# A change to a kernel

A Trainium2 kernel in Tile. Each change is traced through the code before it is run; then its result is given, and at the end why.

## The inputs

From the reference program:

~~~python
D_MODEL = 1024
BATCH = 1
SEQ = 512
DEPTH = 2
N_MIXERS = 2
N_NSA_LAYERS = (DEPTH + 1) // 2
N_RG_LAYERS = DEPTH // 2
EPS = 1e-6
NSA_HEADS = 16
NSA_GROUPS = 4
NSA_HPG = NSA_HEADS // NSA_GROUPS
HEAD_DIM = 64
CMP_STRIDE = 16
CMP_BLOCK = 2 * CMP_STRIDE
CMP_HIDDEN = 256
SEL_BLOCK = 64
SEL_TOP_N = 8
WINDOW = 512
Q_BLOCK = 128
N_BRANCH = 3
Q_DIM = NSA_HEADS * HEAD_DIM
KV_DIM = NSA_GROUPS * HEAD_DIM
NSA_IN = Q_DIM + 6 * KV_DIM + N_BRANCH * NSA_HEADS
RNN_WIDTH = 1408
RNN_BLOCKS = 16
RNN_BLOCK_W = RNN_WIDTH // RNN_BLOCKS
CONV_WIDTH = 4
RG_C = 8.0
FFN_HIDDEN = ((8 * D_MODEL // 3 + 255) // 256) * 256
kernel_name = "hybrid_nsa_rglru_block"
_drawn_inputs = setup_inputs
def setup_inputs(seed: int = 0) -> dict:
    key = jax.random.key(seed)
    ks = jax.random.split(key, 24)
    nrm = lambda k, shape, s: jax.random.normal(k, shape, jnp.float32) * s
    D, NN, NR = D_MODEL, N_NSA_LAYERS, N_RG_LAYERS
    a0 = jax.random.uniform(ks[20], (NR, RNN_WIDTH), jnp.float32, 0.9, 0.999)
    s0 = a0 ** (1.0 / RG_C)
    return {
        "x": nrm(ks[0], (BATCH, SEQ, D), 1.0),
        "c": nrm(ks[1], (BATCH, D), 1.0),
        "ada_w": nrm(ks[2], (DEPTH, D, 6 * D), 0.5 * D ** -0.5),
        "ada_b": nrm(ks[3], (DEPTH, 6 * D), 0.02),
        "norm1_g": 1.0 + nrm(ks[4], (DEPTH, D), 0.1),
        "norm2_g": 1.0 + nrm(ks[5], (DEPTH, D), 0.1),
        "nsa_w_in": nrm(ks[6], (NN, D, NSA_IN), D ** -0.5),
        "nsa_w_out": nrm(ks[7], (NN, Q_DIM, D), Q_DIM ** -0.5),
        "nsa_cmp_pos": nrm(ks[8], (NN, 2, CMP_BLOCK, HEAD_DIM), 0.1),
        "nsa_cmp_w1": nrm(ks[9], (NN, 2, CMP_BLOCK * HEAD_DIM, CMP_HIDDEN), (CMP_BLOCK * HEAD_DIM) ** -0.5),
        "nsa_cmp_w2": nrm(ks[10], (NN, 2, CMP_HIDDEN, HEAD_DIM), CMP_HIDDEN ** -0.5),
        "nsa_q_gain": 1.0 + nrm(ks[11], (NN, HEAD_DIM), 0.1),
        "nsa_k_gain": 1.0 + nrm(ks[12], (NN, N_BRANCH, HEAD_DIM), 0.1),
        "rg_w_in": nrm(ks[13], (NR, D, 2 * RNN_WIDTH), D ** -0.5),
        "rg_conv_w": nrm(ks[14], (NR, CONV_WIDTH, RNN_WIDTH), CONV_WIDTH ** -0.5),
        "rg_conv_b": nrm(ks[15], (NR, RNN_WIDTH), 0.02),
        "rg_w_a": nrm(ks[16], (NR, RNN_BLOCKS, RNN_BLOCK_W, RNN_BLOCK_W), RNN_BLOCK_W ** -0.5),
        "rg_b_a": nrm(ks[17], (NR, RNN_BLOCKS, RNN_BLOCK_W), 0.02),
        "rg_w_x": nrm(ks[18], (NR, RNN_BLOCKS, RNN_BLOCK_W, RNN_BLOCK_W), RNN_BLOCK_W ** -0.5),
        "rg_b_x": nrm(ks[19], (NR, RNN_BLOCKS, RNN_BLOCK_W), 0.02),
        "rg_lam": jnp.log(s0) - jnp.log1p(-s0),
        "rg_w_out": nrm(ks[21], (NR, RNN_WIDTH, D), RNN_WIDTH ** -0.5),
        "ffn_w_in": nrm(ks[22], (DEPTH, D, 2 * FFN_HIDDEN), D ** -0.5),
        "ffn_w_out": nrm(ks[23], (DEPTH, FFN_HIDDEN, D), FFN_HIDDEN ** -0.5),
    }
def setup_inputs(seed=0):
    import zlib
    import numpy as np
    out = dict(_drawn_inputs(seed))
    spreads = {}
    factors = {'nsa_cmp_pos': 5.393,
     'nsa_q_gain': 8.0,
     'nsa_k_gain': 8.0,
     'rg_conv_b': 2.905,
     'rg_b_a': 58.665,
     'rg_b_x': 23.326}
    for name, (base, spread) in spreads.items():
        noise = np.random.default_rng([zlib.crc32(name.encode()), seed]).standard_normal(out[name].shape)
        drawn = base * np.exp(spread * noise) if base else spread * noise
        out[name] = __import__('jax').numpy.asarray(drawn.astype(out[name].dtype))
    for name, factor in factors.items():
        out[name] = (out[name] * factor).astype(out[name].dtype)
    return out
~~~

## The kernel

This version passes the check below. Parts that the changes do not touch are left out, as marked.

~~~python
import numpy as np
from contextlib import ExitStack, contextmanager
from functools import partial
import concourse.bass as bass
import concourse.tile as tile
from concourse import mybir
F32 = mybir.dt.float32
F32R = mybir.dt.float32r
BF16 = mybir.dt.bfloat16
AF = mybir.ActivationFunctionType
OP = mybir.AluOpType
AX = mybir.AxisListType.X
PSUM = bass.MemoryType.PSUM
D = 1024
S = 512
KT = D // 128
NT = S // 128
ALL = slice(0, S)
HALVES = (slice(0, S // 2), slice(S // 2, S))
EPS = 1e-6
NEG = -1e30
GROUPS = 4
HPG = 4
HD = 64
NCMP = S // 16 - 1
RW = 1408
RT = RW // 128
BW = 88
FH = 2816
HT = FH // 128
def rg_order():
    order, edge = [], []
    for j in range(RT):
        ch = list(range(128 * j, 128 * j + 128))
        p, q = -(128 * j) % BW, (128 * j + 128) % BW
        edge.append((p, q))
        if j % 2 == 0:
            left, full, right = ch[:p], ch[p:128 - q], ch[128 - q:]
            ch = right + full[:64 - q] + left + full[64 - q:]
        order += ch
    return np.array(order), edge
RG_ORDER, RG_EDGE = rg_order()
def gate_sources(j):
    if j % 2:
        ends = [(j - 1, 0, RG_EDGE[j - 1][1]), (j + 1, 64, RG_EDGE[j + 1][0])]
        (k, r0, n), short = sorted(ends, key=lambda e: -e[2])
        return [[(j, 0, 128)], [(k, r0, -(-n // 32) * 32), short]]
    return [[(k, 0, 128)] for k in (j - 1, j, j + 1) if 0 <= k < RT]
VEC = {}
def _vec_layout():
    o = 0
    for name, n in (("ada_b", 96), ("n1", 16), ("n2", 16), ("cw", 44), ("cb", 11),
                    ("ba", 11), ("bx", 11), ("lam", 11), ("qg", 1), ("kg", 3), ("pos", 32)):
        VEC[name] = o
        o += n
    return o
NVEC = _vec_layout()
def step(name):
    def wrap(f):
        def run(self, *a, **k):
            with self.pri(name):
                return f(self, *a, **k)
        return run
    return wrap
class Split:
    def __init__(self, parts):
        self.parts = parts
    def __getitem__(self, s):
        for c, hi, lo in self.parts:
            if c.start <= s.start and s.stop <= c.stop:
                t = slice(s.start - c.start, s.stop - c.start)
                return hi[:, t], lo[:, t]
        raise IndexError(s)
class Build:
    def __init__(self, ctx, tc, ins, out):
        self.ctx, self.tc, self.nc = ctx, tc, tc.nc
        self.ins, self.out = ins, out
        pool = lambda name, **k: ctx.enter_context(tc.tile_pool(name=name, bufs=1, **k))
        self.const = pool("const")
        self.big = pool("big")
        self.wp = pool("wp")
        self.wk = pool("wk")
        self.ps = pool("ps", space=PSUM)
        self.rot = 0
    hold = None
    per_chunk = 1
    PRIORITY = {
        "ada1": -140, "ada2": -20, "ck": -60, "cmp": -60, "comb": 90, "exp": -170, "fill": -6, "first2": -40,
        "first4": -20, "gates": -60, "gproj": -25, "idle": -40, "krms": -20, "kt": 60, "late": 30, "lo": -300, "max": 20,
        "mod1": -100, "mod2": 40, "mod3": -66, "nsc1": -41, "nsc2": -40, "pres3": -20, "psplit": 10, "pv": 15,
        "q": -9, "qk": -33, "qr": 20, "res": 140, "scale": 60, "scan": -300, "turn": -8, "up": -100, "ws2": -20
    }
    phase = 0
    @contextmanager
    def pri(self, name):
        off = self.PRIORITY.get(f"{name}{self.phase}", self.PRIORITY.get(name, 0))
        self.tc.cur_priority -= off
        yield
        self.tc.cur_priority += off
    SLOTS = {"A": 24, "B": 28, "K": 8, "T": 9}
    KW = 1056
    def slot(self, tag, dt=F32, name=None, w=512):
        t = self.big.tile([128, self.KW if tag == "K" else 512], dt, name=name or f"slot{tag}", tag=tag,
                          bufs=self.SLOTS[tag])
        return t[:, :w]
    def pair(self, dt=F32, name=None):
        t = self.slot("K", dt, name, 1024)
        return t[:, :512], t[:, 512:]
    BANKS = {"mm": 1, "sc": 3, "tr": 3, "pv": 1}
    ROT = ["mm", "sc", "tr", "sc", "tr", "sc", "tr", "pv"]
    TAGS = ["tr", "tr", "tr", "pv", "mm", "sc", "sc", "sc"]
    def bank(self, tag=None):
        if tag is None:
            tag = self.ROT[self.rot % 8]
            self.rot += 1
        return self.ps.tile([128, 512], F32, name="bank_" + tag, tag=tag, bufs=self.BANKS[tag])
    def setup(self):
        nc, c = self.nc, self.const
        row = self.raw(self.ins["c"], D)[:1]
        self.x, self.early = [], []
        for n in range(KT):
            self.x.append(self.slot("A", name="x"))
            nc.sync.dma_start(self.x[n], self.ins["x"][:, n])
            if n >= KT - 2:
                self.early.append(self.raw(self.ins["ada_w"][0, KT * (n - KT + 2)], D, True))
        self.vec = c.tile([128, NVEC], F32, name="vec")
        nc.sync.dma_start(self.vec, self.ins["vec"])
        self.ones = c.tile([128, 128], F32, name="ones")
        nc.vector.memset(self.ones, 1.0)
        self.cond = c.tile([128, D], F32, name="cond")
        b = [self.bank("sc") for _ in range(2)]
        self.idle_bank = self.bank("mm")
        nc.scalar.activation(self.cond[:, 0:1], self.ones[:, 0:1], AF.Silu)
        self.warm(8, self.ones)
        for h in range(2):
            nc.tensor.matmul(b[h], self.ones[:1], row[:, 512 * h:512 * h + 512], start=True, stop=True)
        for h in range(2):
            nc.scalar.activation(self.cond[:, 512 * h:512 * h + 512], b[h], AF.Silu)
        self.mhalf = c.tile([128, 16], F32, name="mhalf")
        nc.vector.memset(self.mhalf, -0.5)
        self.ident = c.tile([128, 128], F32, name="ident")
# ... lines 142 to 144 left out
        self.identb = c.tile([128, 128], BF16, name="identb")
# ... lines 146 to 154 left out
        m = self.mask = c.tile([128, 640], BF16, name="mask")
# ... lines 156 to 160 left out
        self.valid = c.tile([128, 1], F32, name="valid")
        nc.gpsimd.affine_select(self.valid, self.ones[:, 0:1], [[-1, 1]], OP.is_ge, 0.0, base=-31,
                                channel_multiplier=1)
        self.mod = {}
    def warm(self, n, src):
        for _ in range(n):
            self.nc.tensor.matmul(self.idle_bank[:, :128], self.ones, src[:, :128], start=True, stop=True)
    def load_x(self, behind):
        self.x = []
        for n in range(KT):
            self.x.append(self.slot("A", name="x"))
            d = self.nc.sync.dma_start(self.x[n], self.ins["x"][:, n])
            self.after(d.ins, behind.ins.name)
    def v(self, name, i, n=1):
        return self.vec[:, VEC[name] + i:VEC[name] + i + n]
    def raw(self, src, w, wide=False):
        t = self.slot("K", name="adaw", w=1024) if wide else self.wp.tile([128, 1024], F32, name="wraw", bufs=4)
        d = self.nc.sync.dma_start(t[:src.shape[0], :w], src)
        if self.hold is not None:
            self.after(d.ins, self.hold.ins.name)
        return t
    def behind(self):
        for l, m, n in self.todo[:self.per_chunk]:
            self.todo.pop(0)
            with self.pri("ada"):
                self.ada(l, m, n, self.behind_on)
    def chunk(self, src, w, how="av"):
        r = self.raw(src, w)
        cut = w // 2 if w == 560 else -(-w // 256) * 128
        parts = []
        for c in (slice(0, cut), slice(cut, w)):
            n = c.stop - c.start
            hi = self.wp.tile([128, 512], F32R, name="whi", bufs=6)[:, :n]
            lo = self.wp.tile([128, 512], F32R, name="wlo", bufs=6)[:, :n]
            with self.pri("ws"):
                self.split(r[:, c], hi, lo, how)
            parts.append((c, hi, lo))
        self.behind()
        return Split(parts)
    def split(self, full, hi, lo, how="av"):
        nc = self.nc
        if how[0] == "a":
            nc.scalar.activation(hi, full, AF.Copy)
        elif how[0] == "v":
            nc.vector.tensor_copy(hi, full)
        else:
            nc.gpsimd.tensor_scalar(hi, full, 1.0, 1.0, op0=OP.mult, op1=OP.mult)
        e = nc.vector if how[1] == "v" else nc.gpsimd
        e.tensor_tensor(lo, full, hi.bitcast(F32), op=OP.subtract)
    def mm3(self, out, w, x, first, last, **k):
        mm = partial(self.nc.tensor.matmul, **k)
        a = mm(out, w[0], x[0], start=first, stop=False)
        mm(out, w[0], x[1], start=False, stop=False)
        return a, mm(out, w[1], x[0], start=False, stop=last)
    def ada(self, l, m, n, engine, w=None):
        nc = self.nc
        if (l, m) not in self.mod:
            self.mod[l, m] = self.const.tile([128, KT], F32, name=f"mod{l}{m}")
        mod = self.mod[l, m][:, n:n + 1]
        if w is None:
            w = self.raw(self.ins["ada_w"][l, KT * m + n], D)
        done = engine.scalar_tensor_tensor(w, w, 1.0, self.cond, op0=OP.mult, op1=OP.mult, accum_out=mod)
        engine.tensor_tensor(mod, mod, self.v("ada_b", 48 * l + KT * m + n), op=OP.add)
        return done
    def rsqrt(self, v, n):
        r = self.wk.tile([128, 16], F32, name="rs_r", bufs=4)[:, :n]
        self.nc.gpsimd.tensor_tensor(r, v, self.mhalf[:, :n], op=OP.pow)
        return r
    def sq_add(self, n, engine, cs=ALL, apart=(KT - 1,)):
# ... lines 230 to 232 left out
        if n == 0:
            self.sq[cs.start] = [t]
            if cs is ALL:
                self.sq[HALVES[1].start] = [t[:, HALVES[1]]]
        elif n in apart:
            self.sq[cs.start].append(t)
        else:
            s = self.sq[cs.start][-1][:, :cs.stop - cs.start]
            engine.tensor_tensor(s, s, t, op=OP.add)
    @step("nsc")
    def norm_scale(self, cs=ALL, behind=None, warm=None):
        nc = self.nc
        w = cs.stop - cs.start
        nt = w // 128
        R = self.bank()
        p = R[:, w:w + nt] if w < 512 else self.bank()[:, :nt]
        parts = self.sq[cs.start]
        for i, t in enumerate(parts):
            for j in range(nt):
                nc.tensor.matmul(p[:, j:j + 1], t[:, 128 * j:128 * j + 128], self.ones[:, 0:1],
                                 start=i == j == 0, stop=t is parts[-1] and j == nt - 1,
                                 skip_group_check=True)
        v = self.wk.tile([128, NT], F32, name="nv", bufs=2)[:, :nt]
        m = nc.vector.tensor_scalar(v, p, 1.0 / D, EPS, op0=OP.mult, op1=OP.add)
        if behind is not None:
            self.after(m.ins, behind.ins.name)
        r = self.rsqrt(v, nt)
        dg = self.slot("T")[:, :w].rearrange("p (a b) -> p a b", a=nt)
        d = nc.vector.tensor_tensor(dg, self.ident[:, None, :].to_broadcast([128, nt, 128]),
                                    r[:, :, None].to_broadcast([128, nt, 128]), op=OP.mult)
        if warm:
            self.after(d.ins, warm[0].ins.name)
            self.warm(warm[1], parts[-1])
        m = nc.tensor.matmul(R[:, :w], self.ones, dg.rearrange("p a b -> p (a b)"), start=True, stop=True)
        if warm:
            with self.pri("idle"):
                self.warm(warm[2], dg.rearrange("p a b -> p (a b)"))
        return R[:, :w]
    def hh_tile(self, n, R, A, B, cs=ALL, to=None):
        nc = self.nc
        t = self.slot("T")[:, cs]
        d = nc.vector.tensor_tensor(t, self.x[n][:, cs], R, op=OP.mult)
        if n == 0:
            self.first_hh = d
        nc.scalar.activation(t, t, AF.Identity, bias=B[:, n:n + 1], scale=A[:, n:n + 1])
        hi, lo = to or (self.slot("A", F32R, "hh"), self.slot("A", F32R, "hh"))
        self.split(t, hi[:, cs], lo[:, cs])
        return hi, lo
    @step("mod")
    def modulate(self, l, which, cs, R=None):
        if cs.start == 0:
            self.hh = [None] * KT
        if R is None:
            R = self.norm_scale(cs)
        A = self.make_A(l, which)
        for n in range(KT):
            self.hh[n] = self.hh_tile(n, R, A, self.mod[l, 0 if which == 1 else 3], cs, self.hh[n])
    @step("first")
    def first(self, src, ts):
        w = [self.chunk(src[t], 1024) for t in ts]
        p = [self.bank() for _ in w]
        for cs in HALVES:
            for k in range(KT):
                x = [t[:, cs] for t in self.hh[k]]
                for i in range(len(w)):
                    self.mm3(p[i][:, cs], w[i][128 * k:128 * k + 128], x, k == 0, k == KT - 1,
                             skip_group_check=True)
        return p
    def make_A(self, l, which, cols=slice(0, 8)):
        A = self.A.get((l, which))
        if A is None:
            A = self.A[l, which] = self.const.tile([128, 8], F32, name=f"A{l}{which}")
        o = VEC["n1" if which == 1 else "n2"] + 8 * l
        m = 1 if which == 1 else 4
        self.nc.vector.scalar_tensor_tensor(A[:, cols], self.mod[l, m][:, cols], 1.0,
                                            self.vec[:, o:o + 8][:, cols], op0=OP.add, op1=OP.mult)
        return A
    def residual(self, n, psum, gate, cs=ALL):
        x = self.x[n][:, cs]
        self.nc.vector.scalar_tensor_tensor(x, psum[:, cs], gate[:, n:n + 1], x, op0=OP.mult, op1=OP.add)
    def ffn(self, l, last):
        nc = self.nc
        self.behind_on = nc.vector
        if l == 0:
            self.todo += [(0, 5, n) for n in range(KT)] + [(1, m, n) for m in (1, 0, 2, 4, 3, 5) for n in range(KT)]
        src = self.ins["ffn_in"][l]
        early = dict(zip((0, HT, 1), self.first(src, (0, HT, 1))))
        if l == 0:
            self.rg_prepare()
        h = []
        for j in range(HT):
            p = []
            for t in (j, HT + j):
                if t not in early:
                    w = self.chunk(src[t], 1024)
                    early[t] = self.bank()
                    for k in range(KT):
                        self.mm3(early[t], w[128 * k:128 * k + 128], self.hh[k], k == 0, k == KT - 1)
                p.append(early[t])
            g = self.slot("T")
            nc.scalar.activation(g, p[0], AF.Silu)
            nc.vector.tensor_tensor(g, g, p[1], op=OP.mult)
            hi, lo = self.pair(F32R, "h") if j >= HT - 8 else (self.slot("B", F32R, "h"), self.slot("B", F32R, "h"))
            self.split(g, hi, lo)
            h.append((hi, lo))
        self.project_out(self.ins["ffn_out"][l], h, self.mod[l, 5], None if last else (1, 1))
    def project_out(self, src, h, gate, then):
        K = len(h)
        step = 1 if K > 16 else 2
        for n0 in list(range(0, KT - step)) + [KT - step]:
            ns = range(n0, n0 + (step if n0 == KT - step else 1))
            b = [self.bank() for _ in ns]
            w = {}
            for cs in HALVES if len(b) == KT - n0 and then is not None else (ALL,):
                for n, p in zip(ns, b):
                    for k in range(K):
                        if (n, k // 8) not in w:
                            k0 = k - k % 8
                            c = slice(128 * k0, 128 * min(k0 + 8, K))
                            w[n, k // 8] = self.chunk(src[n, :, c], c.stop - c.start)
                        o = 128 * (k % 8)
                        self.mm3(p[:, cs], w[n, k // 8][o:o + 128], [t[:, cs] for t in h[k]],
                                 k == 0, k == K - 1, skip_group_check=True)
                    with self.pri("pres"):
                        self.residual(n, p, gate, cs)
                    if then is None:
                        self.nc.sync.dma_start(self.out[n][:, cs], self.x[n][:, cs])
                    else:
                        self.sq_add(n, self.nc.gpsimd, cs)
                if cs is not ALL and then is not None:
                    if cs.start == 0:
                        while self.todo:
                            self.behind()
                    self.modulate(*then, cs)
    def nsa(self):
        nc, tc = self.nc, self.tc
        for n in range(KT):
            self.sq_add(n, nc.vector, apart=range(1, KT))
        first, last = [self.ada(0, m, 0, nc.vector, self.early[m]) for m in (0, 1)]
        R = self.norm_scale(behind=first, warm=(last, 6, 0))
        with tc.tile_pool(name="nsa", bufs=1) as np_:
            self.np_ = np_
            self.V, self.qs, self.oT, self.cells, self.ends = {}, {}, {}, [], []
            self.gates = np_.tile([128, NT, 48], F32, name="gates")
            self.qg = np_.tile([128, 1], F32, name="qg")
            nc.vector.tensor_scalar(self.qg, self.v("qg", 0), HD ** -0.5, None, op0=OP.mult)
            hh = self.hh = []
            cb = [self.bank(t) for t in self.TAGS[:4]]
            wb = [self.bank(t) for t in self.TAGS[4:]]
            for k in range(KT):
                for m in (0, 1) if k else ():
                    d = self.ada(0, m, k, nc.vector, self.raw(self.ins["ada_w"][0, KT * m + k], D, True))
                    if k == 1:
                        self.after(d.ins, self.first_hh.ins.name)
                A = self.make_A(0, 1, slice(k, k + 1))
                hh.append(self.hh_tile(k, R, A, self.mod[0, 0]))
                w = self.chunk(self.ins["nsa_w1"][k], 1024)
                for t in range(4):
                    s = slice(128 * t, 128 * t + 128)
                    self.mm3(cb[t], w[s], hh[k], k == 0, k == KT - 1)
                for i in range(NT):
                    s = slice(128 * i, 128 * i + 128)
                    self.mm3(wb[i], (hh[k][0][:, s], hh[k][1][:, s]),
                             w[512:1024], k == 0, k == KT - 1)
            self.K = {g: [self.slot("K", F32R, f"K{g}", self.KW) for _ in range(2)] for g in range(GROUPS)}
            self.todo += [(0, m, n) for m in (2, 4, 3) for n in range(KT)]
            self.behind_on = nc.vector
            ct = [self.slot("T", name="ct") for _ in cb]
            for t, b in zip(ct, cb):
                nc.scalar.activation(t, b, AF.Copy)
            wr = self.key_rms([b[:, :256] for b in wb])
            self.values([b[:, 256:] for b in wb], "w")
            s1 = self.sel(1, self.TAGS[:4])
            kn = self.key_norm([b[:, :256] for b in wb], wr)
            self.values([b[:, :256] for b in s1], "s")
            s0 = self.sel(0, self.TAGS[4:])
            self.key_tiles(kn, "w")
# ... lines 410 to 412 left out
            kn2 = self.key_norm([b[:, :256] for b in s0], sr)
            hid.append(self.compress(1, flat[1]))
            self.key_tiles(kn2, "s")
            self.per_chunk = 2
# ... lines 417 to 419 left out
            for g in range(1, GROUPS - 1):
                q.append(self.queries(g, ("pv", "mm") if g % 2 else ("sc", "sc")))
                if g == 1:
                    self.compressed_keys(ck)
                self.query_tiles(g - 1, q[g - 1])
            self.late = {1: lambda: q.append(self.queries(3, ("pv", "mm"))),
                         0: lambda: self.query_tiles(2, q[2]),
                         3: lambda: self.query_tiles(3, q[3])}
# ... lines 428 to 430 left out
    def after(self, later, earlier):
        self.tc.add_manual_dep(later, earlier, mybir.DependencyInfo(
            mybir.DependencyClass.NoSync, mybir.DependencyReason.DATA), reason="order")
    @step("krms")
    def key_rms(self, banks):
        nc = self.nc
        ss = self.wk.tile([128, NT, GROUPS], F32, name="kss")
        for i in range(NT):
            t = self.slot("T")
            nc.scalar.activation(t[:, :256], banks[i], AF.Square)
            nc.vector.tensor_reduce(ss[:, i], t[:, :256].rearrange("p (g d) -> p g d", g=GROUPS),
                                    axis=AX, op=OP.add)
        v = self.wk.tile([128, 16], F32, name="kv", bufs=4)[:, :16]
        nc.vector.tensor_scalar(v, ss.rearrange("p a b -> p (a b)"), 1.0 / HD, EPS,
                                op0=OP.mult, op1=OP.add)
        return self.rsqrt(v, 16).rearrange("p (a b) -> p a b", a=NT)
    def key_norm(self, banks, r):
        nc = self.nc
        kn = []
        for i in range(NT):
            t = self.slot("T", name="kn")
            nc.vector.tensor_tensor(
                t.rearrange("p (g e d) -> p g e d", g=GROUPS, e=2),
                banks[i].rearrange("p (g d) -> p g d", g=GROUPS)[:, :, None, :]
                .to_broadcast([128, GROUPS, 2, HD]),
                r[:, i, :, None, None].to_broadcast([128, GROUPS, 2, HD]), op=OP.mult)
            kn.append(t)
        return kn
    def values(self, banks, br):
        nc = self.nc
        for i in range(NT):
            V = self.V[br, i] = self.slot("B", F32R, "V").rearrange("p (g d) -> p g d", g=GROUPS)
            src = banks[i].rearrange("p (g d) -> p g d", g=GROUPS)
            nc.scalar.activation(V[:, :, 0:HD], src, AF.Copy)
            nc.vector.tensor_tensor(V[:, :, HD:], src, V[:, :, 0:HD].bitcast(F32), op=OP.subtract)
    @step("kt")
    def key_tiles(self, kn, br):
        for g in range(GROUPS):
            p = self.bank("tr")
            for i in range(NT):
                col = 3 - i if br == "w" else i
                self.nc.tensor.transpose(p[:, 128 * col:128 * col + 128],
                                         kn[i][:, 128 * g:128 * g + 128], self.ident)
            self.keys(g, slice(0, 512) if br == "w" else slice(544, 1056), p, 2 if br == "w" else 1)
    def keys(self, g, cols, psum, gi):
        nc = self.nc
        gain = self.v("kg", gi)
        hi, lo = (t[:, cols] for t in self.K[g])
        nc.scalar.activation(hi, psum, AF.Copy, scale=gain)
        nc.vector.scalar_tensor_tensor(lo, psum, gain, hi.bitcast(F32), op0=OP.mult, op1=OP.subtract)
    def blocks(self, kv, ct, engine):
        nc = self.nc
# ... lines 483 to 503 left out
    def compress(self, kv, flat):
# ... lines 505 to 515 left out
        bias = self.wk.tile([128, 2], F32, name="cb", bufs=2)
# ... lines 517 to 521 left out
    def compressed(self, kv, hid):
# ... lines 523 to 530 left out
        if kv == 0:
            ss = self.wk.tile([128, 1], F32, name="css", bufs=1)
            nc.scalar.activation(t[:, :HD], o[:, :HD], AF.Square, accum_out=ss)
            v = self.wk.tile([128, 1], F32, name="cv", bufs=1)
# ... lines 535 to 540 left out
        V = V2[0:32]
        for g in range(GROUPS):
            nc.scalar.activation(t[0:32, HD * g:HD * g + HD], o[32 * g:32 * g + 32, :HD], AF.Copy)
        src = t[0:32, :256].rearrange("p (g d) -> p g d", g=GROUPS)
# ... lines 545 to 547 left out
    def compressed_keys(self, kn):
        p = self.bank("tr")
        self.nc.tensor.transpose(p[:, :128], kn, self.ident)
        for g in range(GROUPS):
            self.keys(g, slice(512, 544), p[:, 32 * g:32 * g + 32], 0)
# ... lines 553 to 567 left out
    def queries(self, g, tags):
        qb = [self.bank(t) for t in tags]
        for k in range(KT):
            if k % 4 == 0:
                w = self.chunk(self.ins["nsa_wq"][g, k // 4], 1024, "av")
            cs = slice(256 * (k % 4), 256 * (k % 4) + 256)
            for i in range(NT):
                s = slice(128 * i, 128 * i + 128)
                self.mm3(qb[i // 2][:, 256 * (i % 2):256 * (i % 2) + 256],
                         (self.hh[k][0][:, s], self.hh[k][1][:, s]), w[cs], k == 0 and i % 2 == 0,
                         k == KT - 1 and i % 2 == 1, skip_group_check=True)
        return [self.query_rms(b) for b in qb]
    @step("qr")
    def query_rms(self, b):
        nc = self.nc
        ss = self.wk.tile([128, 2, HPG], F32, name="qss", bufs=1)
        t = self.slot("T")
        nc.scalar.activation(t, b, AF.Square)
        nc.vector.tensor_reduce(ss, t.rearrange("p (i h d) -> p i h d", i=2, h=HPG), axis=AX, op=OP.add)
        v = self.wk.tile([128, 16], F32, name="kv", bufs=4)[:, :8]
        nc.vector.tensor_scalar(v, ss.rearrange("p a b -> p (a b)"), 1.0 / HD, EPS,
                                op0=OP.mult, op1=OP.add)
        return b, self.rsqrt(v, 8).rearrange("p (a b) -> p a b", a=2)
    def query_norm(self, b, r):
        t = self.slot("T", name="qn")
        self.nc.vector.tensor_tensor(t.rearrange("p (i h d) -> p i h d", i=2, h=HPG),
                                     b.rearrange("p (i h d) -> p i h d", i=2, h=HPG),
                                     r[:, :, :, None].to_broadcast([128, 2, HPG, HD]), op=OP.mult)
        return t
# ... lines 597 to 611 left out
    ORDER = (3, 0, 2, 1)
    ORDER_LAST = (0, 1, 3, 2)
    LEAD = 3
    def items(self):
        for g in range(GROUPS):
            for i in self.ORDER if g < GROUPS - 1 else self.ORDER_LAST:
                parts = [[("c", "s", "w")], [("c", "w"), ("s",)], [("c", "w"), ("s",)], [("c",), ("w",), ("s",)]][i]
                for x, brs in enumerate(parts):
                    yield g, i, brs, x == 0, x == len(parts) - 1
    def attention(self):
# ... lines 622 to 625 left out
        for t, (g, i, brs, first, last) in enumerate(items):
            while ahead < min(t + self.LEAD + 1, len(items)):
                wait = self.room(*items[ahead][1:3])
                if wait is None:
                    break
                P[ahead] = self.softmax(*items[ahead][:3], wait)
# ... lines 632 to 663 left out
        R = self.norm_scale(HALVES[0])
        for _ in self.w_out_last(HALVES[1]):
# ... lines 666 to 681 left out
    def softmax(self, g, i, brs, behind):
        nc, mm = self.nc, self.nc.tensor.matmul
        q = self.qs[g, i]
        L = 128 * (i + 1)
        nb = len(brs)
        nm, sm, r = (self.np_.tile([128, 12], F32, name=x, tag=x, bufs=6)[:, :HPG * nb]
                     .rearrange("p (h b) -> p h b", h=HPG) for x in ("nm", "sm", "rr"))
        P, cell = {}, {}
        pc = self.np_.tile([128, HPG, 32], F32, name="pc", bufs=2) if "c" in brs else None
# ... lines 691 to 760 left out
    def room(self, i, brs):
        cells = (len(brs) - ("c" in brs)) * -(-HPG // (512 // (128 * (i + 1))))
        t = len(self.cells) - 1
        cap = 16 if t < 15 else 12
        held = cells
        while t >= 0 and held + self.cells[t] <= cap:
            held += self.cells[t]
            t -= 1
        if t >= len(self.ends):
            return None
        self.cells.append(cells)
        return t + 1
    def weigh(self, g, i, brs, P, o, first, last):
        nc, mm = self.nc, self.nc.tensor.matmul
        units = []
# ... lines 776 to 800 left out
        self.ends.append(end)
    def w_out(self, part):
        k0, kn = ((0, 4), (4, 2))[part]
        per = 8 // kn
# ... lines 805 to 816 left out
    def w_out_last(self, cs):
        if cs.start == 0:
            self.wl = [self.chunk(self.ins["nsa_wo"][6 + c], 1024) for c in range(2)]
        for n in range(KT):
            if n % 2 == 0:
                yield
            b = self.bank("mm" if cs.start == 0 else None)
            for k in range(2):
                o = 128 * (2 * (n % 4) + k)
                self.mm3(b[:, cs], self.wl[n // 4][o:o + 128], [t[:, cs] for t in self.oT[6 + k]], k == 0, k == 1)
            self.residual(n, b, self.mod[0, 2], cs)
            self.sq_add(n, self.nc.gpsimd, cs)
    def rg_prepare(self):
# ... lines 830 to 849 left out
        self.sp_neg = c.tile([128, RT], F32, name="sp_neg")
        self.sp_pos = c.tile([128, RT], F32, name="sp_pos")
        nc.vector.tensor_scalar(self.sp_neg, e, -8.0, None, op0=OP.mult)
        nc.vector.tensor_scalar(self.sp_pos, e, 8.0, None, op0=OP.mult)
    def rg(self):
        nc, tc = self.nc, self.tc
        src = self.ins["rg_in"]
        early = dict(zip((RT, RT + 1, RT + 2), self.first(src, (RT, RT + 1, RT + 2))))
        def project(t):
            if t in early:
                return early[t]
            w = self.chunk(src[t], 1024)
            b = self.bank()
            for k in range(KT):
                s = slice(128 * k, 128 * k + 128)
                self.mm3(b, w[s], self.hh[k], k == 0, k == KT - 1)
            return b
        u, us, r, iu, vv = {}, {}, {}, {}, {}
        def conv(j):
            b = project(RT + j)
            up = self.slot("T")
            with self.pri("up"):
                nc.scalar.activation(up, b, AF.Copy)
            u[j] = self.slot("B", name="u")
            tap = lambda k: self.v("cw", RT * k + j)
            nc.vector.tensor_scalar(u[j], up, tap(3), self.v("cb", j), op0=OP.mult, op1=OP.add)
            for d in (1, 2, 3):
                nc.vector.scalar_tensor_tensor(u[j][:, d:], up[:, :S - d], tap(3 - d), u[j][:, d:],
                                               op0=OP.mult, op1=OP.add)
            us[j] = self.pair(F32R, "us")
            self.split(u[j], *us[j])
        pos = 0
        def gates(j):
# ... lines 883 to 886 left out
            xs = []
            for src in ks:
                if len(src) == 1:
                    xs.append((128, us[src[0][0]]))
                    continue
                edge = self.pair(F32R, "edge")
                at = 0
                for k, r0, rn in src:
                    for to, full in zip(edge, us[k]):
                        nc.gpsimd.tensor_scalar(to[at:at + rn], full[r0:r0 + rn].bitcast(F32), 1.0, 1.0,
                                                op0=OP.mult, op1=OP.mult)
                    at += rn
                xs.append((at, edge))
            bs = []
            for gt in range(2):
                b = self.bank()
                for x, (rows, u2) in enumerate(xs):
                    s = slice(128 * (gt * n + x), 128 * (gt * n + x) + 128)
                    self.mm3(b, [t[:rows] for t in w[s]], [t[:rows] for t in u2], x == 0, x == n - 1)
                bs.append(b)
            r[j] = self.slot("B", name="r")
            nc.scalar.activation(r[j], bs[0], AF.Sigmoid, bias=self.v("ba", j))
            ig = self.slot("T")
            nc.scalar.activation(ig, bs[1], AF.Sigmoid, bias=self.v("bx", j))
            nc.gpsimd.tensor_tensor(u[j], u[j], ig, op=OP.mult)
            if j < 8 and j % 2 == 0:
                vv[j], vv[j + 1] = self.pair(name="vv")
            elif j >= 8:
                vv[j] = self.slot("B", name="vv")
            return nc.scalar.activation(vv[j], r[j], AF.Tanh, scale=self.sp_pos[:, j:j + 1])
        done = 0
        for j in range(RT):
            conv(j)
            while done < RT and (j == RT - 1 or min(done + 1, RT - 1) < j):
                with self.pri("gates"):
                    end = gates(done)
                done += 1
        with self.pri("gproj"):
            gb = [project(j) for j in range(8)]
        for j in range(RT):
            e = nc.scalar.activation(r[j], r[j], AF.Exp, scale=self.sp_neg[:, j:j + 1])
            self.after(e.ins, end.ins.name)
            t = self.slot("T")
            nc.scalar.activation(t, r[j], AF.Square)
            nc.vector.scalar_tensor_tensor(vv[j], t, 1.0, vv[j], op0=OP.add, op1=OP.mult)
        end = e
        for j in range(RT):
            e = nc.scalar.activation(vv[j], vv[j], AF.Sqrt)
            self.after(e.ins, end.ins.name)
            with self.pri("scan"):
                nc.vector.tensor_tensor(vv[j], vv[j], u[j], op=OP.mult)
                nc.vector.tensor_tensor_scan(vv[j], r[j], vv[j], 0.0, op0=OP.mult, op1=OP.add)
        end = e
        y = []
        for j in range(RT):
            b = gb[j] if j < 8 else project(j)
            g = self.slot("B", name="g")
            e = nc.scalar.activation(g, b, AF.Gelu_apprx_tanh)
            self.after(e.ins, end.ins.name)
            nc.vector.tensor_tensor(g, g, vv[j], op=OP.mult)
            hi = self.slot("B", F32R, "yh")
            lo = self.slot("B", F32R, "yl")
            self.split(g, hi, lo)
            y.append((hi, lo))
        self.project_out(self.ins["rg_out"][0], y, self.mod[1, 2], (1, 2))
    def run(self):
        self.A = {}
        self.todo = []
        self.sq = {}
        self.setup()
        self.nsa()
        self.phase = 2
        self.ffn(0, False)
        self.phase = 3
        self.rg()
        self.phase = 4
        self.ffn(1, True)
def body(tc, ins, out):
    with ExitStack() as ctx:
        Build(ctx, tc, ins, out).run()
def tiles(w):
    K, N = w.shape
    return np.ascontiguousarray(w.reshape(K // 128, 128, N // 128, 128).transpose(2, 1, 0, 3)
                                .reshape(N // 128, 128, K))
def rows(w, per):
    K, N = w.shape
    return np.ascontiguousarray(w.reshape(K // 128 // per, per, 128, N).transpose(0, 2, 1, 3)
                                .reshape(K // 128 // per, 128, per * N))
def cols(v):
    return v.reshape(-1, 128).T
def layout(inp):
    a = {k: np.asarray(v) for k, v in inp.items()}
    o = {}
    o["x"] = np.ascontiguousarray(a["x"][0].T.reshape(KT, 128, S).transpose(1, 0, 2))
    two = lambda t: np.concatenate([t, t], axis=-1)
    pos = a["nsa_cmp_pos"][0].reshape(2, 16, 2, HD).transpose(2, 3, 0, 1).reshape(128, 32)
    o["vec"] = np.ascontiguousarray(np.concatenate([
        cols(a["ada_b"]), cols(a["norm1_g"]), cols(a["norm2_g"]),
        cols(a["rg_conv_w"][0][:, RG_ORDER]), cols(a["rg_conv_b"][0][RG_ORDER]),
        cols(a["rg_b_a"].reshape(RW)[RG_ORDER]), cols(a["rg_b_x"].reshape(RW)[RG_ORDER]),
        cols(a["rg_lam"][0][RG_ORDER]), two(a["nsa_q_gain"]).T, two(a["nsa_k_gain"][0]).T,
        pos], axis=1))
    o["c"] = np.ascontiguousarray(a["c"])
    o["ada_w"] = np.ascontiguousarray(a["ada_w"].transpose(0, 2, 1).reshape(2, 6 * KT, 128, D))
    w = a["nsa_w_in"][0]
    o["nsa_w1"] = rows(np.concatenate([w[:, 1024:1536], w[:, 2048:2560]], axis=1), 1)
    o["nsa_ws"] = np.stack([rows(np.concatenate([w[:, 1536 + 256 * h:1792 + 256 * h],
                                                 w[:, 2560 + 24 * h:2584 + 24 * h]], axis=1), 2)
                            for h in range(2)])
    o["nsa_wq"] = np.stack([rows(w[:, 256 * g:256 * g + 256], 4) for g in range(GROUPS)])
    o["cmp_w1"] = np.stack([rows(a["nsa_cmp_w1"][0, kv], 4) for kv in range(2)])
    o["cmp_w2"] = np.ascontiguousarray(a["nsa_cmp_w2"][0].reshape(2, 2, 128, HD).transpose(2, 0, 1, 3))
    wo = a["nsa_w_out"][0].reshape(8, 128, 8, 128)
    part = lambda k, kn: wo[k:k + kn].reshape(kn, 128, kn, 8 // kn, 128).transpose(2, 1, 3, 0, 4) \
        .reshape(kn, 128, 1024)
    o["nsa_wo"] = np.concatenate([part(0, 4), part(4, 2), part(6, 2)])
    two = np.concatenate([RG_ORDER, RW + RG_ORDER])
    o["rg_in"] = tiles(a["rg_w_in"][0][:, two])
    o["rg_out"] = tiles(a["rg_w_out"][0][RG_ORDER])[None]
    g = []
    big = []
    for name in ("rg_w_a", "rg_w_x"):
        b = np.zeros((RW, RW), a[name].dtype)
        for n in range(RW // BW):
            b[BW * n:BW * n + BW, BW * n:BW * n + BW] = a[name][0, n]
        big.append(b[RG_ORDER][:, RG_ORDER])
    for j in range(RT):
        for b in big:
            for src in gate_sources(j):
                w = np.concatenate([b[128 * k + r0:128 * k + r0 + rn, 128 * j:128 * j + 128] for k, r0, rn in src])
                g.append(np.pad(w, ((0, 128 - len(w)), (0, 0))))
    o["rg_g"] = np.ascontiguousarray(np.concatenate(g, axis=1))
    o["ffn_in"] = np.stack([tiles(a["ffn_w_in"][l]) for l in range(2)])
    o["ffn_out"] = np.stack([tiles(a["ffn_w_out"][l]) for l in range(2)])
    return o
def kernel(**inputs):
    import concourse.bacc as bacc
    from concourse.bass_utils import run_bass_kernel_spmd
    arrays = layout(inputs)
    nc = bacc.Bacc("TRN2", target_bir_lowering=False, num_devices=1)
    ins = {k: nc.dram_tensor(f"in_{k}", v.shape, mybir.dt.from_np(v.dtype), kind="ExternalInput").ap()
           for k, v in arrays.items()}
    out = nc.dram_tensor("out_0", (KT, 128, S), F32, kind="ExternalOutput").ap()
    with tile.TileContext(nc) as tc:
        body(tc, ins, out)
    r = run_bass_kernel_spmd(nc, [{f"in_{k}": v for k, v in arrays.items()}], core_ids=[0])
# ... lines 1033 to 1035 left out
~~~

## The check

Each version is built for the chip and then run in the instruction-level simulator with its race detector on. The run must end, and the outputs must be finite and agree with the reference within bounds. A version can fail by a data race, a semaphore race, a deadlock, NaN or inf, wrong values, a read of memory that it has not written, or a refusal by the build. The simulator fills memory that was never written with NaN and refuses most reads of bytes that still belong to an earlier tile. Tile gives a tile its slot at its first write; tiles of one tag take their slots in the order in which the code first writes them, while other ready work may be reordered; a deadlock over slots is found when the kernel is built.

## Change 1, to the kernel above

~~~diff
--- before.py
+++ after.py
@@ -27,6 +27,7 @@
 RT = RW // 128
 BW = 88
 FH = 2816
+NP = 3
 HT = FH // 128
 def rg_order():
     order, edge = [], []
@@ -287,6 +288,161 @@
         A = self.make_A(l, which)
         for n in range(KT):
             self.hh[n] = self.hh_tile(n, R, A, self.mod[l, 0 if which == 1 else 3], cs, self.hh[n])
+    def both(self, full):
+        out = [self.place(), self.place()]
+        self.split(full, *(t[:, :full.shape[1]] for t in out))
+        return out
+    def place(self):
+        self.placed += 1
+        if self.placed <= 16:
+            return self.slot("A", F32R, "tc")
+        if self.placed % 2:
+            self.wide = self.pair(F32R, "tcw")
+        return self.wide[(self.placed + 1) % 2]
+    @step("mod")
+    def modulate_blocks(self, l, which, cs, R=None):
+        nc = self.nc
+        h = KT // 2
+        lo, hi = slice(0, 256), slice(256, 512)
+        if R is None:
+            R = self.norm_scale(cs)
+        A = self.make_A(l, which)
+        B = self.mod[l, 0 if which == 1 else 3]
+        def part(n, t):
+            nc.vector.tensor_tensor(t, self.x[n][:, cs], R, op=OP.mult)
+            nc.scalar.activation(t, t, AF.Identity, bias=B[:, n:n + 1], scale=A[:, n:n + 1])
+        def sub(out, a, b):
+            nc.vector.tensor_tensor(out, a, b, op=OP.subtract)
+        if cs.start == 0:
+            self.placed = 0
+            self.right = {}
+            self.b1 = [self.slot("B", name="b1") for _ in range(h)]
+            for k, t in enumerate(self.b1):
+                part(k, t[:, lo])
+                part(k + h, t[:, hi])
+                p = self.both(t)
+                self.right[1, k] = [x[:, lo] for x in p]
+                self.right[2, k] = [x[:, hi] for x in p]
+            return
+        b1, b2 = self.b1, [self.slot("T", name="b2") for _ in range(h)]
+        tt = [self.slot("B", name="t12") for _ in range(h)]
+        halves = []
+        for k in range(h):
+            part(k, b2[k][:, lo])
+            sub(tt[k][:, lo], b2[k][:, lo], b1[k][:, lo])
+            halves.append(self.both(tt[k][:, lo]))
+            self.right[5, k] = [x[:, lo] for x in halves[k]]
+        for k in range(h):
+            part(k + h, b2[k][:, hi])
+            sub(b1[k][:, lo], b2[k][:, hi], b2[k][:, lo])
+            self.right[3, k] = [x[:, lo] for x in self.both(b2[k][:, hi])]
+        for k in range(h):
+            sub(tt[k][:, hi], b2[k][:, hi], tt[k][:, lo])
+            sub(b1[k][:, hi], b1[k][:, hi], tt[k][:, hi])
+            p = self.both(b1[k])
+            self.right[7, k] = [x[:, lo] for x in p]
+            self.right[4, k] = [x[:, hi] for x in p]
+            p = [x[:, hi] for x in halves[k]]
+            self.split(tt[k][:, hi], *p)
+            self.right[6, k] = p
+    def ffn_blocks(self, l):
+        nc = self.nc
+        src = self.ins["ffn_in"][l]
+        a_, b_ = slice(0, 256), slice(256, 512)
+        early = 6
+        h, J = [], {}
+        class Pair:
+            pass
+        def weight(full):
+            hi = self.wp.tile([128, 512], F32R, name="whi", bufs=6)
+            lo = self.wp.tile([128, 512], F32R, name="wlo", bufs=6)
+            with self.pri("ws"):
+                self.split(full, hi, lo)
+            return hi, lo
+        def load(j):
+            p = J[j] = Pair()
+            v, g = self.raw(src[j], 1024), self.raw(src[HT + j], 1024)
+            p.a11, p.a12, p.a21, p.a22 = v[:, :512], v[:, 512:], g[:, :512], g[:, 512:]
+        def sums(j):
+            p = J[j]
+            p.s1, p.s2 = [self.slot("B", name="ws") for _ in range(2)] if j < NP else self.pair(name="ws")
+            p.s4 = self.slot("B" if j < NP else "T", name="ws4")
+            with self.pri("wsum"):
+                nc.vector.tensor_tensor(p.s1, p.a21, p.a22, op=OP.add)
+                nc.vector.tensor_tensor(p.s2, p.s1, p.a11, op=OP.subtract)
+                nc.vector.tensor_tensor(p.a21, p.a11, p.a21, op=OP.subtract)
+                nc.vector.tensor_tensor(p.s4, p.a12, p.s2, op=OP.subtract)
+        def product(i, full, out, first=False, last=False):
+            w = weight(full)
+            for k in range(KT // 2):
+                s = slice(128 * k, 128 * k + 128)
+                self.mm3(out, (w[0][:, s], w[1][:, s]), self.right[i, k], first and k == 0,
+                         last and k == KT // 2 - 1, skip_group_check=True)
+        def run(i, j):
+            p = J[j]
+            if i == 1:
+                p.ab = self.bank()
+                product(1, p.a11, p.ab[:, a_], first=True)
+                p.st = self.slot("T", name="st")
+                nc.scalar.activation(p.st[:, a_], p.ab[:, a_], AF.Copy)
+            elif i == 2:
+                product(2, p.a12, p.ab[:, b_])
+                p.f = self.slot("T", name="g") if j < early else self.slot("B", name="f")
+                nc.vector.tensor_tensor(p.f[:, a_], p.ab[:, b_], p.st[:, a_], op=OP.add)
+                nc.scalar.activation(p.f[:, a_], p.f[:, a_], AF.Silu)
+            elif i == 5:
+                p.c = self.bank()[:, a_]
+                product(5, p.s1, p.c, first=True)
+                p.s = self.slot("T", name="s")
+                nc.scalar.activation(p.s[:, a_], p.c, AF.Copy)
+            elif i == 6:
+                product(6, p.s2, p.ab[:, a_])
+                nc.scalar.activation(p.st[:, b_], p.ab[:, a_], AF.Copy)
+            elif i == 3:
+                product(3, p.s4, p.c, last=True)
+            elif i == 7:
+                product(7, p.a21, p.ab[:, a_])
+                nc.vector.tensor_tensor(p.f[:, b_], p.c, p.st[:, b_], op=OP.add)
+                nc.scalar.activation(p.f[:, b_], p.f[:, b_], AF.Silu)
+                nc.vector.tensor_tensor(p.s[:, a_], p.ab[:, a_], p.s[:, a_], op=OP.add)
+                nc.vector.tensor_tensor(p.f[:, b_], p.f[:, b_], p.s[:, a_], op=OP.mult)
+            elif i == 4:
+                product(4, p.a22, p.ab[:, a_], last=True)
+                nc.vector.tensor_tensor(p.f[:, a_], p.f[:, a_], p.ab[:, a_], op=OP.mult)
+                if j < early:
+                    hl = self.slot("B", F32R, "h"), self.slot("B", F32R, "h")
+                    self.split(p.f, *hl)
+                    h.append(hl)
+                else:
+                    h.append(p.f)
+        for j in range(NP):
+            load(j)
+            for i in (1, 2):
+                run(i, j)
+        for j in range(NP):
+            sums(j)
+        for i in (5, 3):
+            for j in range(NP):
+                run(i, j)
+        for i in (6, 7, 4):
+            for j in range(NP):
+                run(i, j)
+        for j in range(NP, HT):
+            load(j)
+            sums(j)
+            for i in (1, 2, 5):
+                run(i, j)
+            if j > NP:
+                run(4, j - 1)
+            for i in (6, 3, 7):
+                run(i, j)
+        run(4, HT - 1)
+        for j in range(early, HT):
+            tag = "A" if j < early + 8 else "B"
+            t = self.pair(F32R, "h") if j >= HT - 6 else (self.slot(tag, F32R, "h"), self.slot(tag, F32R, "h"))
+            self.split(h[j], *t)
+            h[j] = t
+        self.project_out(self.ins["ffn_out"][l], h, self.mod[l, 5], None)
     @step("first")
     def first(self, src, ts):
         w = [self.chunk(src[t], 1024) for t in ts]
@@ -363,7 +519,7 @@
                     if cs.start == 0:
                         while self.todo:
                             self.behind()
-                    self.modulate(*then, cs)
+                    (self.modulate_blocks if then == (1, 2) else self.modulate)(*then, cs)
     def nsa(self):
         nc, tc = self.nc, self.tc
         for n in range(KT):
@@ -960,7 +1116,7 @@
         self.phase = 3
         self.rg()
         self.phase = 4
-        self.ffn(1, True)
+        self.ffn_blocks(1)
 def body(tc, ins, out):
     with ExitStack() as ctx:
         Build(ctx, tc, ins, out).run()
~~~

### Trace

1. The hunks, in order.
 - `NP = 3`: a constant, the number of leading weight pairs run together.
 - New `both`/`place`: take tag "A" tiles for the first 16 calls, then halves of tag "K" pairs.
 - New `modulate_blocks`: tag "B" tiles `b1` and `t12`, tag "T" tiles `b2`, the dictionary `self.right`; it writes no `self.hh`.
 - New `ffn_blocks`: `wraw`, `whi`, `wlo`, `ws`, `ws4`, `st`, `f`, `s` and `h` tiles, and two banks per j.
 - `project_out`: for `then == (1, 2)` it calls `modulate_blocks`.
 - `run`: the last layer calls `ffn_blocks(1)` in place of `ffn(1, True)`.

2. Is the algebra right? In `b1[k]`, `lo` is B11 (k-tile k, tokens 0-255) and `hi` is B21 (k-tile k+4, same tokens). In `b2[k]`, `lo` is B12 and `hi` is B22.
 - `tt lo` = B12-B11 = T1 (right 5). `b1 lo` = B22-B12 = T3 (right 7). `tt hi` = B22-T1 = T2 (right 6). `b1 hi` = B21-T2 = -T4 (right 4).
 - Weights: s1 = A21+A22, s2 = s1-A11, `a21` becomes A11-A21 = S3 after s1 has read it, s4 = A12-s2.
 - C11 = M1+M2 goes through Silu in `f[a_]`. U2 = M1+M6 is copied to `st[b_]`. C12 = (M5+M3)+U2. C22 = (U2+M7)+M5. C21 = U2+M7+A22(-T4).
 These are the Winograd formulas, and Silu falls on the rows from `src[j]`, as in `ffn`. No sign is wrong.

3. Do the PSUM groups hold up? For `p.ab`, `product(1, ..., first=True)` issues the only start in that bank. Product 2 then writes `ab[:, b_]` with start False. The Trainium skill's PSUM page says the first flag clears the bits of the whole 2 KiB bank and that a later write onto clear bits overwrites. So M2 lands fresh, and products 6, 7 and 4 add onto M1. `p.c` gets its own `self.bank()` with one start, at product 5. Reading `ab[:, a_]` between products is a synchronised read in mid-group, which the same page allows on the hardware, and every product passes `skip_group_check=True`. Each VectorE `tensor_tensor` takes at most one PSUM input, for example `p.c` with `p.st[:, b_]`. This closes.

4. Do the `wraw` tiles stall at the start? `bufs=4`, and `load(0)` to `load(2)` ask for v0, g0, v1, g1, v2, g2. The fifth tile, v2, needs a release. The last reader of v0 is `p.s4 = a12 - s2` in `sums(0)`, which needs only g0, v0 and tag "B" tiles, and nothing from j=2. So v0 frees for v2. Likewise `sums(1)` frees v1, whose slot can serve g2. `sums` appears later in the code, but ready work may be reordered. With slots drawn from a free pool there is no cycle here, as no `wraw`-dependent tile stands between v2 and `sums(0)` in tag "B".

5. Tag "B", 28 slots, at the handover. `project_out` of the recurrent layer holds 22 tiles, `yh` and `yl` for 11 j. The first-half `modulate_blocks` adds four `b1`: 26. The second half adds four `t12`, which would make 30, but the second-half matmuls that finish with `y` come earlier and need no new tag "B" tile. `y` can drain, so the question closes. Later, `b1` and `t12` have their last accesses in `modulate_blocks`. For j<3 the `ws` and `ws4` tiles are nine. At the end, h for j<6 makes 12 and f for j=6..21 makes 16, which is exactly 28.

6. Tag "A", 24 slots. `self.x` holds eight throughout, because `residual` in the last `project_out` still updates them. `place` gives 16 "tc" tiles. That is 24, possible once the recurrent layer's `hh` (16 tiles) is finished, and its last `project` comes before `project_out`. The tag is then exactly full while the products run.

7. Tag "K", 8 slots. Count the calls of `place`, two for each `both`:
 - first half, `p = self.both(t)` for k=0..3: calls 1 to 8, tag "A";
 - second half, `halves.append(self.both(tt[k][:, lo]))`: calls 9 to 16, tag "A", with no new tiles later for T2, which goes to the `hi` parts;
 - `self.right[3, k] = [... self.both(b2[k][:, hi])]`: calls 17 to 24;
 - `p = self.both(b1[k])`: calls 25 to 32.
 From call 17 on, an odd call runs `self.wide = self.pair(F32R, "tcw")`, and the even call returns its other half. Calls 17, 19, ..., 31 are eight, so eight "K" tiles are made. Index check: call 17 gives (17+1)%2 = 0 and call 18 gives 1, so no half is shared by mistake.
 `SLOTS` says `"K": 8`, and the diff does not alter it. After `modulate_blocks` all eight slots hold right operands 3, 7 and 4. Earlier holders such as `vv`, `us` and `edge` end within `rg`, so filling these eight is possible.

8. How long are those eight held? `run(3, j)`, `run(7, j)` and `run(4, j)` read `self.right[3, k]`, `self.right[7, k]` and `self.right[4, k]` for k=0..3 at every j from 0 to 21. Each right-3 pair is last read at `run(3, 21)`, and each right-7/4 pair at `run(4, HT - 1)`. None frees earlier.

9. Who else asks for "K"? In `sums`: `p.s1, p.s2 = [self.slot("B", name="ws") ...] if j < NP else self.pair(name="ws")`.
 - Trips j=0, 1, 2 take "B", so the first block is unaffected.
 - Trip j=3 calls `self.pair`, which is `self.slot("K", dt, name, 1024)`: the ninth "K" tile. Its first write is `nc.vector.tensor_tensor(p.s1, p.a21, p.a22, op=OP.add)`. It needs one of the eight slots released.
 - A release needs `run(3, 21)` or later. Before it, `run(5, 3)`, `run(6, 3)` and `run(3, 3)` need s1, s2 and s4 of j=3. `run(3, 21)` itself needs `p.s4` of j=21, which is computed from `p.s2` of j=21, a "K" tile first written after the one of j=3 in the same tag.
 So the write at j=3 waits for a read that waits on a later tile of that tag.

10. Can reordering escape this? The right tiles cannot come after `ws`, because their writes precede it within tag "K". Could a pair be half used and so freed early? Slots belong to whole tiles, and each pair's hi and lo are both read by `mm3`. Could the left-out lines raise the slot count? `slot` passes `bufs=self.SLOTS[tag]`, and the printed dictionary gives 8. The cycle stays closed, on every schedule.

11. Remaining places, briefly. `h` for j>=16 also takes six "K" pairs after the products, which would fit once the right operands are freed. `h` for j=6..13 takes 16 "A" tiles at the same point. The "hi" part of each right-5/6 tile is written by `self.split(tt[k][:, hi], *p)` before product 6 reads it. GpSimd gets no PSUM operand in the new code.

12. Weighing. The algebra, the PSUM flags and the "A" and "B" counts close. The "K" count does not: eight long-lived right tiles fill eight slots, and the `ws` pair of j=3 asks for a ninth that can only come free after j=21. This is certain and does not depend on timing. The forecast is a deadlock over slots, found when the kernel is built.

Verdict before the run: it deadlocks (chance of passing: 4 in 100).

### Result

The version deadlocked.

~~~text
DeadlockException: Deadlock detected!
Tile ws_10737 (needed by I-10739, InstTensorTensor from kernel.py::371) is waiting for a slot of tag 'K' of pool 'big' (bufs=8); all of that tag's slots are held by tcw_10258, tcw_10264, tcw_10270, tcw_10276, tcw_10281, tcw_10288, tcw_10295, tcw_10302.
Tile wraw_10994 (needed by I-10995, InstDMACopy from kernel.py::179) is waiting for a slot of tag 'wraw' (without tag= or offset=, a tile's tag is its name) of pool 'wp' (bufs=4); all of that tag's slots are held by wraw_10733, wraw_10735, wraw_10853, wraw_10855.
If the tiles on a line above must be live at the same time, raise bufs= for their tag or give some of them another tag.
  line 1186, in kernel: with tile.TileContext(nc) as tc:
~~~

## Trying a fix

Step 9 found it: `ws_10737` is the pair of j=3 from `sums`, refused by tag 'K' with bufs=8, whose holders `tcw_10258` to `tcw_10302` are the eight tiles counted in step 7. Right operand 3 fills only half of its four pairs, so packing them frees two slots.

~~~diff
--- before.py
+++ after.py
@@ -336,5 +336,9 @@
             part(k + h, b2[k][:, hi])
             sub(b1[k][:, lo], b2[k][:, hi], b2[k][:, lo])
-            self.right[3, k] = [x[:, lo] for x in self.both(b2[k][:, hi])]
+            if k % 2 == 0:
+                packed = [self.place(), self.place()]
+            p = [x[:, hi if k % 2 else lo] for x in packed]
+            self.split(b2[k][:, hi], *p)
+            self.right[3, k] = p
         for k in range(h):
             sub(tt[k][:, hi], b2[k][:, hi], tt[k][:, lo])
~~~

Right operand 3 now takes calls 17 to 20, operands 7 and 4 take calls 21 to 28: six "K" tiles, leaving two of eight for the `ws` pairs. The closing `h` pairs need six after the products. Total space is unchanged. Tag "B" still reaches exactly 28, tag "T" reaches nine in the first block, and numeric error of the block products, or a fault behind the deadlock, remains the main risk. Chance of passing: 82 in 100.

The patched version passed the check.

The pass confirms that six held pairs and two free slots let the build order every `ws` write, with values in bounds in the simulator; the patched version was not run on a chip. The patch cures the fault: right operand 3 is stored packed and no product is dropped. It gives up no part of the change, but only two `ws` pairs of tag "K" can be live at once.

## Why change 1 failed

Rule, with `bufs=self.SLOTS[tag]` slots to a tag: a tile keeps its slot until its last access has finished, so operands read on every trip of a loop take their slots out of use for the whole loop. Before the change `modulate` kept its results in tag "A", and `ffn` asked for "K" only at `j >= HT - 8`: eight `h` pairs for eight slots, with no longer-lived holder beside them. The message's second line, on tag 'wraw', follows from the first: with `sums(3)` stopped, the four weight tiles of j=3 and j=4 are not released, and the load of j=5 waits.

On a chip. The build stops while the instructions are being ordered, so no program exists and nothing reaches a chip.

The trace in hindsight. Steps 7, 8 and 9 decided it and hold: the count of the held pairs, how long they are held, and the later request on their tag. The patched version keeps the order of the first trips, so its pass bears out step 4 on `wraw` at j=0 to 2, and steps 2 and 3 on values and PSUM flags in the simulator. It also bears out that the exactly full counts of tags "A" and "B" in steps 5 and 6 can be scheduled. No deciding step rested on left-out lines.

To carry over. When operands kept for a whole loop move into a shared slot tag, count their tiles against that tag's `bufs` and look for any later per-trip request on the same tag, including one that starts only after the first few trips (here `j < NP`).
